# A change to a kernel

A Trainium2 kernel in Tile for eight cores. Each change is traced through the code before it is run; then its result is given, and at the end why.

## The inputs

From the reference program:

~~~python
D_MODEL = 1024
BATCH = 1
SEQ = 256
DEPTH = 2
N_MIXERS = 2
N_RG_LAYERS = (DEPTH + 1) // 2
N_AT_LAYERS = DEPTH // 2
NORM_EPS = 1e-6
LRU_WIDTH = D_MODEL
LRU_N_BLOCKS = 4
LRU_BLOCK_W = LRU_WIDTH // LRU_N_BLOCKS
CONV_WIDTH = 4
LRU_C = 8.0
A_MIN, A_MAX = 0.9, 0.999
ATT_WIDTH = D_MODEL
N_HEADS = 8
HEAD_DIM = ATT_WIDTH // N_HEADS
ROT_DIM = HEAD_DIM // 4
ROPE_THETA = 500000.0
MOBA_BLOCK = 256
MOBA_TOPK = 3
Q_CHUNK = 16
kernel_name = "hybrid_rglru_moba_gated"
_drawn_inputs = setup_float32
def setup_float32(seed: int = 0) -> dict:
    key = jax.random.key(0)
    ks = jax.random.split(key, 20)
    na, nb = N_RG_LAYERS, N_AT_LAYERS
    f32 = jnp.float32
    def nrm(k, shape, fan_in):
        return jax.random.normal(k, shape, f32) * (fan_in ** -0.5)
    a_c = jax.random.uniform(ks[9], (na, LRU_WIDTH), f32, A_MIN, A_MAX)
    a0 = a_c ** (1.0 / LRU_C)
    lam = jnp.log(a0) - jnp.log1p(-a0)
    return {
        "x": jax.random.normal(ks[0], (BATCH, SEQ, D_MODEL), f32),
        "rg_norm": 1.0 + 0.02 * jax.random.normal(ks[1], (na, D_MODEL), f32),
        "rg_w_in": nrm(ks[2], (na, D_MODEL, 2 * LRU_WIDTH), D_MODEL),
        "rg_conv_w": nrm(ks[3], (na, CONV_WIDTH, LRU_WIDTH), CONV_WIDTH),
        "rg_conv_b": 0.01 * jax.random.normal(ks[4], (na, LRU_WIDTH), f32),
        "rg_w_rgate": nrm(ks[5], (na, LRU_N_BLOCKS, LRU_BLOCK_W, LRU_BLOCK_W), LRU_BLOCK_W),
        "rg_b_rgate": 0.01 * jax.random.normal(ks[6], (na, LRU_N_BLOCKS, LRU_BLOCK_W), f32),
        "rg_w_igate": nrm(ks[7], (na, LRU_N_BLOCKS, LRU_BLOCK_W, LRU_BLOCK_W), LRU_BLOCK_W),
        "rg_b_igate": 0.01 * jax.random.normal(ks[8], (na, LRU_N_BLOCKS, LRU_BLOCK_W), f32),
        "rg_lambda": lam,
        "rg_w_out": nrm(ks[10], (na, LRU_WIDTH, D_MODEL), LRU_WIDTH),
        "at_norm": 1.0 + 0.02 * jax.random.normal(ks[11], (nb, D_MODEL), f32),
        "at_w_in": nrm(ks[12], (nb, D_MODEL, 4 * ATT_WIDTH), D_MODEL),
        "at_w_out": nrm(ks[13], (nb, ATT_WIDTH, D_MODEL), ATT_WIDTH),
        "final_norm": 1.0 + 0.02 * jax.random.normal(ks[14], (D_MODEL,), f32),
    }
def setup_float32(seed=0):
    import zlib
    import numpy as np
    out = dict(_drawn_inputs(seed))
    spreads = {}
    factors = {'rg_norm': 6.063,
     'rg_b_rgate': 8.0,
     'rg_b_igate': 8.0,
     'at_norm': 8.0,
     'final_norm': 2.879}
    for name, (base, spread) in spreads.items():
        noise = np.random.default_rng([zlib.crc32(name.encode()), seed]).standard_normal(out[name].shape)
        drawn = base * np.exp(spread * noise) if base else spread * noise
        out[name] = __import__('jax').numpy.asarray(drawn.astype(out[name].dtype))
    for name, factor in factors.items():
        out[name] = (out[name] * factor).astype(out[name].dtype)
    return out
def setup_inputs():
    return {k: jnp.asarray(v).astype(jnp.bfloat16) for k, v in setup_float32(0).items()}
~~~

## The kernel

This version passes the check below.

~~~python
import contextlib
import math
import numpy as np
import concourse.bass as bass
from concourse import mybir
AF = mybir.ActivationFunctionType
OP = mybir.AluOpType
AX = mybir.AxisListType
BF = mybir.dt.bfloat16
F32 = mybir.dt.float32
HF = mybir.dt.float16
ALL8 = ("core_a", "core_b", "hbm")
PAIR = ("core_a", "core_b")
def input_shard_spec():
    return {
        "rg_conv_w": (None, None, PAIR),
        "rg_conv_b": (None, PAIR),
        "rg_w_rgate": (None, PAIR, None, "hbm"),
        "rg_b_rgate": (None, PAIR, "hbm"),
        "rg_w_igate": (None, PAIR, None, "hbm"),
        "rg_b_igate": (None, PAIR, "hbm"),
        "rg_lambda": (None, ALL8),
        "rg_w_out": (None, None, ALL8),
        "at_norm": (None, ALL8),
        "at_w_out": (None, None, ALL8),
        "final_norm": (ALL8,),
    }
def rope_tables():
    pos = np.arange(256, dtype=np.float32)
    inv = np.float32(500000.0) ** (-np.arange(0, 32, 2, dtype=np.float32) / np.float32(32))
    ang = (pos[:, None] * inv[None, :]).astype(np.float32)
    c, s = np.cos(ang).T, np.sin(ang).T
    t = np.zeros((32, 512), np.float32)
    t[0:16, 0:256] = c
    t[16:32, 0:256] = c
    t[0:16, 256:512] = s
    t[16:32, 256:512] = s
    return t
def kernel(tc, ins, outs):
    nc = tc.nc
    out = outs[0]
    x = ins["x"]
    EPS = 1e-6
    ET = mybir.EngineType
    V, S, G, T = nc.vector, nc.scalar, nc.gpsimd, nc.tensor
    rope_d = nc.inline_tensor(rope_tables(), name="rope_tab")
    NLE = "natural_log_exp_and_others"
    EXPS = "exp_and_others"
    with (
        tc.sbuf_pool(name="sb", bufs=1) as sb,
        tc.psum_pool(name="ps", bufs=1) as pp,
        tc.manual_schedule(engines={ET.PE, ET.Activation, ET.DVE, ET.SP, ET.Pool}),
    ):
        def st(shape, dt, name):
            return sb.tile(shape, dt, name=name)
        def pt(shape, dt, name, bank):
            return pp.tile(shape, dt, name=name, tag=f"bank{bank}")
        zw = st([128, 512], BF, "zw")
        V.memset(zw[:], 0.0)
        win = ins["rg_w_in"][0].rearrange("(p k) c -> p k c", k=8)
        wa_src = ins["at_w_in"][0].rearrange("(k p) c -> p k c", p=128)
        xr = [st([128, 1024], BF, f"xr{t}") for t in range(2)]
        nc.sync.dma_start(out=xr[0][:], in_=x[0, 0:128])
        S.dma_start(out=xr[1][:], in_=x[0, 128:256])
        S.preload_act_table_set(NLE)
        lamc, bri, gatc = st([128, 1], BF, "lamc"), st([128, 2], BF, "bri"), st([128, 1], BF, "gatc")
        S.dma_start(out=lamc[:], in_=ins["rg_lambda"][0].unsqueeze(1))
        S.dma_start(out=bri[:, 0:1], in_=ins["rg_b_rgate"][0, 0].unsqueeze(1))
        S.dma_start(out=bri[:, 1:2], in_=ins["rg_b_igate"][0, 0].unsqueeze(1))
        onesb = st([128, 128], BF, "onesb")
        G.memset(onesb[:], 1.0)
        ident = st([128, 128], BF, "ident")
        G.affine_select(ident[:], onesb[:], pattern=[[-1, 128]], compare_op=OP.is_equal, fill=0.0, base=0, channel_multiplier=1)
        prmA = st([5, 256], BF, "prmA")
        gx = st([128, 8], BF, "gx")
        G.dma_start(out=gx[:], in_=ins["rg_norm"][0].rearrange("(p k) -> p k", k=8))
        G.dma_start(out=prmA[0:4, :], in_=ins["rg_conv_w"][0])
        G.dma_start(out=prmA[4:5, :], in_=ins["rg_conv_b"][:, :])
        def pair(shape, dt, name):
            return [st(shape, dt, f"{name}{t}") for t in range(2)]
        y, ye = pair([128, 128], HF, "y"), pair([128, 8, 128], HF, "ye")
        x1g, x1e = pair([128, 128], HF, "x1g"), pair([128, 8, 128], HF, "x1e")
        s1, s1e = st([128, 2], F32, "s1"), st([128, 8, 2], F32, "s1e")
        og, oe = pair([128, 128], HF, "og"), pair([128, 8, 128], HF, "oe")
        fin, fine = pair([128, 128], BF, "fin"), pair([128, 8, 128], BF, "fine")
        s3, s3e = pair([128, 1], F32, "s3"), pair([128, 8, 1], F32, "s3e")
        gfin = st([128, 128], BF, "gfin")
        shared = [b[:] for b in (*ye, *x1e, s1e, *oe, *fine, *s3e)]
        coll = contextlib.ExitStack()
        cc = coll.enter_context(tc.collective(replica_groups=[list(range(8))], shared_outs=shared, sems=11))
        onesf = st([128, 128], F32, "onesf")
        G.memset(onesf[:], 1.0)
        identf = st([128, 128], F32, "identf")
        G.affine_select(identf[:], onesf[:], pattern=[[-1, 128]], compare_op=OP.is_equal, fill=0.0, base=0, channel_multiplier=1)
        epst = st([128, 1], F32, "epst")
        G.memset(epst[:], EPS)
        mhalf = st([128, 2], F32, "mhalf")
        G.memset(mhalf[:], -0.5)
        xb = st([128, 2, 259], HF, "xb")
        G.memset(xb[:, :, 0:3], 0.0)
        pid = nc.sync.partition_id()
        wxb = [st([128, 4, 256], BF, f"wxb{h}") for h in range(2)]
        for h in range(2):
            nc.sync.dma_start(out=wxb[h][:], in_=win[:, 4 * h:4 * h + 4, bass.ds((pid // 2) * 256, 256)])
        wri = st([128, 2, 256], BF, "wri")
        nc.sync.dma_start(out=wri[:, :, 0:128], in_=ins["rg_w_rgate"][0, 0].rearrange("(j p) e -> p j e", p=128))
        nc.sync.dma_start(out=wri[:, :, 128:256], in_=ins["rg_w_igate"][0, 0].rearrange("(j p) e -> p j e", p=128))
        wg = st([128, 8, 128], BF, "wg")
        nc.sync.dma_start(out=wg[:], in_=win[:, :, bass.ds(pid * 128 + 1024, 128)])
        wo1 = st([128, 8, 128], BF, "wo1")
        nc.sync.dma_start(out=wo1[:], in_=ins["rg_w_out"][0].rearrange("(k p) d -> p k d", p=128))
        xc = st([128, 2, 128], BF, "xc")
        nc.sync.dma_start(out=xc[:], in_=x[0].rearrange("(t p) d -> p t d", p=128)[:, :, bass.ds(pid * 128, 128)])
        nc.sync.dma_start(out=gatc[:], in_=ins["at_norm"][0].unsqueeze(1))
        wa = [st([128, 8, 128], BF, f"wa{j}") for j in range(4)]
        wo2 = st([128, 8, 128], BF, "wo2")
        for j in (1, 0):
            nc.sync.dma_start(out=wa[j][:], in_=wa_src[:, :, bass.ds(pid * 128 + 1024 * j, 128)])
        rope = st([32, 512], F32, "rope")
        nc.sync.dma_start(out=rope[:], in_=rope_d[:, :])
        for j in (3, 2):
            nc.sync.dma_start(out=wa[j][:], in_=wa_src[:, :, bass.ds(pid * 128 + 1024 * j, 128)])
        def warm(n, w=None, bank=7):
            dps = pt([128, 512], F32, "warm", bank)
            for _ in range(n):
                T.matmul(dps[:], zw[:, 0:128] if w is None else w, zw[:], start=True, stop=True)
        warm(5)
        xT = st([128, 8, 256], HF, "xT")
        ssq = st([128, 2], F32, "ssq")
        scr = [st([128, 1024], BF, f"scr{t}") for t in range(2)]
        xps = [pt([128, 4, 256], BF, "xTp0", 0), pt([128, 2, 256], BF, "xTp1", 1), pt([128, 2, 256], BF, "xTp2", 7)]
        def xslot(k):
            return xps[max(k // 2 - 1, 0)][:, k % (4 if k < 4 else 2), :]
        for k in range(8):
            T.transpose(xslot(k)[:, 0:128], xr[0][:, k::8], ident[:])
        gxf = st([128, 8], F32, "gxf")
        V.scalar_tensor_tensor(scr[0][:], xr[0][:], 1.0, xr[0][:], OP.mult, OP.mult, accum_out=ssq[:, 0:1])
        V.tensor_copy(gxf[:], gx[:])
        for k in range(8):
            T.transpose(xslot(k)[:, 128:256], xr[1][:, k::8], ident[:])
        S.activation(scr[1][:], xr[1][:], AF.Square, accum_out=ssq[:, 1:2])
        lnms = st([128, 2], F32, "lnms")
        rst1 = st([128, 2], F32, "rst1")
        S.activation(lnms[:], ssq[:], AF.Ln, bias=epst[:], scale=1.0 / 1024)
        S.activation(rst1[:], lnms[:], AF.Exp, scale=-0.5)
        pps = pt([128, 16], BF, "prmp", 6)
        T.transpose(pps[:, 0:5], prmA[:, 0:128], ident[0:5, 0:5])
        T.transpose(pps[:, 6:11], prmA[:, 128:256], ident[0:5, 0:5])
        prm = st([128, 2, 6], F32, "prm")
        for k in range(2):
            V.tensor_scalar(xT[:, k, :], xps[0][:, k, :], gxf[:, k:k + 1], None, OP.mult)
        V.tensor_tensor(xT[:, 2:4, :], xps[0][:, 2:4, :], gxf[:, 2:4].unsqueeze(2).broadcast_to([128, 2, 256]), OP.mult)
        V.tensor_copy(prm[:, 0, 0:5], pps[:, 0:5])
        V.tensor_copy(prm[:, 1, 0:5], pps[:, 6:11])
        V.tensor_tensor(xT[:, 4:6, :], xps[1][:, 0:2, :], gxf[:, 4:6].unsqueeze(2).broadcast_to([128, 2, 256]), OP.mult)
        for k in (6, 7):
            S.activation(xT[:, k, :], xps[2][:, k - 6, :], AF.Copy, scale=gxf[:, k:k + 1])
        lamf, gatf_ = st([128, 1], F32, "lamf"), st([128, 1], F32, "gatf")
        V.tensor_copy(lamf[:], lamc[:])
        lam = lamf[:]
        l4 = st([128, 4], F32, "l4")
        V.tensor_scalar(l4[:, 0:1], lam, -1.0, None, OP.mult)
        V.tensor_tensor(l4[:, 0:1], l4[:, 0:1], lam, OP.min)
        dgc = st([128, 2, 4, 128], HF, "dgc")
        for j in range(2):
            for tap in range(4):
                G.affine_select(dgc[:, j, tap, :], prm[:, j, tap:tap + 1].broadcast_to([128, 128]), pattern=[[-1, 128]], compare_op=OP.is_equal, fill=0.0, base=0, channel_multiplier=1)
        rbp = pt([128, 256], F32, "rB1p", 5)
        rB1 = st([128, 256], F32, "rB1")
        xbp = [pt([128, 256], F32, f"xbp{j}", 2 + j) for j in range(2)]
        for k in range(4):
            for j in range(2):
                T.matmul(xbp[j][:], wxb[0][:, k, j * 128:(j + 1) * 128], xT[:, k, :], start=(k == 0), stop=False)
            if k == 1:
                for t in range(2):
                    T.matmul(rbp[:, t * 128:(t + 1) * 128], rst1[:, t:t + 1].broadcast_to([128, 128]), identf[:], start=True, stop=True)
        S.activation(rB1[:], rbp[:], AF.Copy)
        for j in range(2):
            for n, k in enumerate((6, 7, 4, 5)):
                T.matmul(xbp[j][:], wxb[1][:, k - 4, j * 128:(j + 1) * 128], xT[:, k, :], start=False, stop=(n == 3))
        S.activation(l4[:, 1:2], l4[:, 0:1], AF.Exp)
        S.activation(l4[:, 2:3], l4[:, 1:2], AF.Ln, bias=1.0)
        S.preload_act_table_set(EXPS)
        for j in range(2):
            V.tensor_tensor(xb[:, j, 3:259], xbp[j][:], rB1[:], OP.mult)
        cl = st([128, 2], F32, "cl")
        V.scalar_tensor_tensor(l4[:, 3:4], lam, 0.0, l4[:, 2:3], OP.min, OP.subtract)
        V.tensor_scalar(cl[:, 0:1], l4[:, 3:4], 4.0, None, OP.mult)
        cvp = [pt([128, 256], F32, f"cvp{j}", j) for j in range(2)]
        xcv = st([128, 2, 256], HF, "xcv")
        for j in range(2):
            for tap in range(4):
                T.matmul(cvp[j][:], dgc[:, j, tap, :], xb[:, j, tap:tap + 256], start=(tap == 0), stop=(tap == 3))
        V.tensor_scalar(xcv[:, 0, :], cvp[0][:], prm[:, 0, 4:5], None, OP.add)
        V.tensor_scalar(xcv[:, 1, :], cvp[1][:], prm[:, 1, 4:5], None, OP.add)
        hb = st([128, 2], F32, "hb")
        V.tensor_scalar(hb[:], bri[:], 0.5, None, OP.mult)
        hv = V.partition_id() % 2
        gps = pt([128, 256], F32, "gps", 5)
        for k in range(4):
            T.matmul(gps[:], wg[:, k, :], xT[:, k, :], start=(k == 0), stop=False)
        gp = [pt([128, 256], F32, f"gate{gi}", 2 + gi) for gi in range(2)]
        for gi in range(2):
            for j in range(2):
                T.matmul(gp[gi][:], wri[:, j, gi * 128:(gi + 1) * 128], xcv[:, j, :], start=(j == 0), stop=(j == 1))
        for k in range(4, 8):
            T.matmul(gps[:], wg[:, k, :], xT[:, k, :], start=False, stop=(k == 7))
        tr = st([128, 256], F32, "tr")
        S.activation(tr[:], gp[0][:], AF.Tanh, bias=hb[:, 0:1], scale=0.5)
        ti = st([128, 256], F32, "ti")
        S.activation(ti[:], gp[1][:], AF.Tanh, bias=hb[:, 1:2], scale=0.5)
        a = st([128, 256], F32, "a")
        S.activation(a[:], tr[:], AF.Exp, bias=cl[:, 0:1], scale=cl[:, 0:1])
        gs = st([128, 256], F32, "gs")
        V.scalar_tensor_tensor(gs[:], gps[:], 0.5, rB1[:], OP.mult, OP.mult)
        tg = st([128, 256], F32, "tg")
        S.activation(tg[:], gs[:], AF.Tanh)
        S.preload_act_table_set(NLE)
        a2 = st([128, 256], F32, "a2")
        V.scalar_tensor_tensor(a2[:], a[:], 1.0 - 2.0 ** -24, a[:], OP.min, OP.mult)
        lv = st([128, 256], F32, "lv")
        S.activation(lv[:], a2[:], AF.Ln, bias=1.0, scale=-1.0)
        mu = st([128, 256], F32, "mu")
        S.activation(mu[:], lv[:], AF.Exp, scale=0.5)
        S.preload_act_table_set(EXPS)
        xi = st([128, 256], F32, "xi")
        V.scalar_tensor_tensor(xi[:], ti[:], 1.0, xcv[:, bass.ds(hv, 1), :].rearrange("p o s -> p (o s)"), OP.add, OP.mult)
        sg = st([128, 256], F32, "sg")
        V.scalar_tensor_tensor(sg[:], tg[:], 1.0, gs[:], OP.add, OP.mult)
        fB = st([128, 256], F32, "fB")
        V.tensor_scalar(fB[:], rB1[:], 1.0, None, OP.min)
        rinv = st([128, 2], F32, "rinv")
        V.reciprocal(rinv[:], rst1[:])
        V.tensor_scalar(rinv[:], rinv[:], 1.0, None, OP.max)
        V.tensor_copy(gatf_[:], gatc[:])
        gatf = gatf_[:]
        u = st([128, 256], F32, "u")
        V.scalar_tensor_tensor(u[:], xi[:], 0.5, mu[:], OP.mult, OP.mult)
        mask = st([128, 128], BF, "mask")
        zeros = st([128, 128], F32, "zeros")
        G.memset(zeros[:], 0.0)
        G.affine_select(mask[:], zeros[:], pattern=[[-1, 128]], compare_op=OP.is_ge, fill=-1e30, base=0, channel_multiplier=1)
        rotm = st([32, 32], HF, "rotm")
        G.memset(zeros[0:32, 0:16], -1.0)
        G.affine_select(rotm[:, 0:16], zeros[0:32, 0:16], pattern=[[-1, 16]], compare_op=OP.is_equal, fill=0.0, base=-16, channel_multiplier=1)
        G.affine_select(rotm[:, 16:32], onesf[0:32, 0:16], pattern=[[-1, 16]], compare_op=OP.is_equal, fill=0.0, base=0, channel_multiplier=1)
        nsem = [0]
        def xchg(dst, src):
            i = nsem[0]
            nsem[0] += 1
            inc = cc.remote_dma_broadcast_einops(dst[:], src[:], remote_sem=cc.sems[i], repeat="R p f -> S p R f")
            cc.wait_inc(cc.sems[i], inc, acquire=[dst[:]])
        hs = st([128, 256], F32, "hscan")
        for t in range(2):
            c = slice(t * 128, (t + 1) * 128)
            V.tensor_tensor_scan(hs[:, c], a[:, c], u[:, c], hs[:, 127:128] if t else 0.0, OP.mult, OP.add)
            V.tensor_tensor(y[t][:], hs[:, c], sg[:, c], OP.mult)
            xchg(ye[t], y[t])
        x1p = [pt([128, 128], F32, f"x1p{t}", t) for t in range(2)]
        x2p = [pt([128, 128], F32, f"x2p{t}", (4, 2)[t]) for t in range(2)]
        for t in range(2):
            T.matmul(x1p[t][:], xc[:, t, :], ident[:], start=True, stop=False)
        for t in range(2):
            T.matmul(x2p[t][:], ident[:], xc[:, t, :], start=True, stop=False)
        warm(21)
        sq = pair([128, 128], BF, "sq")
        sqp = pt([128, 2], F32, "sqp", 6)
        for t in range(2):
            c = slice(t * 128, (t + 1) * 128)
            for r in range(8):
                T.matmul(x1p[t][:], wo1[:, r, :], ye[t][:, r, :], start=False, stop=(r == 7))
            V.scalar_tensor_tensor(x1g[t][:], x1p[t][:], gatf, fB[:, c], OP.mult, OP.mult)
            S.activation(sq[t][:], x1p[t][:], AF.Square)
        for t in range(2):
            T.matmul(sqp[:, t:t + 1], sq[t][:], onesb[:, 0:1], start=True, stop=True)
            if t == 0:
                warm(2)
        V.tensor_copy(s1[:], sqp[:])
        xchg(x1e[0], x1g[0])
        xchg(x1e[1], x1g[1])
        xchg(s1e, s1)
        V.memset(wo2[:, 0, 0:1], 0.0)
        nc.sync.dma_start(out=wo2[:], in_=ins["at_w_out"][0].rearrange("(k p) d -> p k d", p=128))
        nc.sync.dma_start(out=gfin[:], in_=ins["final_norm"][:].unsqueeze(0).broadcast_to([128, 128]))
        kq = [pt([128, 2, 128], F32, f"kq{t}", (1, 3)[t]) for t in range(2)]
        kqs = pair([128, 2, 128], HF, "kqs")
        rp = [pt([32, 2, 128], F32, f"rp{t}", 5) for t in range(2)]
        g2p = pt([128, 256], F32, "g2p", 0)
        vp = [pt([128, 128], F32, f"vp{t}", (7, 6)[t]) for t in range(2)]
        rb2p = pt([128, 256], F32, "rB2p", 6)
        ssq2, ms2, rst2, rst2f = (st([128, 2], F32, n) for n in ("ssq2", "ms2", "rst2", "rst2f"))
        rB2 = st([128, 256], F32, "rB2")
        t1, t2 = pair([32, 2, 128], F32, "rt1"), pair([32, 2, 128], F32, "rt2")
        kT = st([128, 256], HF, "kT")
        gs2, tg2, sg2 = st([128, 256], F32, "gs2"), st([128, 256], F32, "tg2"), st([128, 256], F32, "sg2")
        vs = st([128, 2, 128], HF, "vs")
        def k_mm(t):
            for r in range(8):
                T.matmul(kq[t][:, 0, :], wa[1][:, r, :], x1e[t][:, r, :], start=(r == 0), stop=(r == 7))
        def q_mm(t):
            for r in range(8):
                T.matmul(kq[t][:, 1, :], wa[0][:, r, :], x1e[t][:, r, :], start=(r == 0), stop=(r == 7))
        def g2_mm(t):
            c = slice(t * 128, (t + 1) * 128)
            for r in range(8):
                T.matmul(g2p[:, c], wa[3][:, r, :], x1e[t][:, r, :], start=(r == 0), stop=(r == 7))
        def v_mm(t):
            for r in range(8):
                T.matmul(vp[t][:], x1e[t][:, r, :], wa[2][:, r, :], start=(r == 0), stop=(r == 7))
        def rstd2():
            V.tensor_reduce(ssq2[:], s1e[:].rearrange("p r t -> p t r"), AX.X, OP.add)
            G.tensor_scalar(ms2[:], ssq2[:], 1.0 / 1024, EPS, OP.mult, OP.add)
            G.tensor_tensor(rst2[:], ms2[:], mhalf[:], OP.pow)
            V.tensor_tensor(rst2f[:], rst2[:], rinv[:], OP.mult)
        def rB2_mm():
            for t in range(2):
                T.matmul(rb2p[:, t * 128:(t + 1) * 128], rst2f[:, t:t + 1].broadcast_to([128, 128]), identf[:], start=True, stop=True)
        def rot_mm(t):
            T.matmul(rp[t][:], rotm[:], kqs[t][0:32, :, :], start=True, stop=True)
        def cos_sin(t, o):
            return rope[:, o + t * 128:o + t * 128 + 128].unsqueeze(1).broadcast_to([32, 2, 128])
        def rope_cos(t, eng):
            eng.tensor_tensor(t1[t][:], kqs[t][0:32, :, :], cos_sin(t, 0), OP.mult)
        def rope_sin(t):
            V.tensor_tensor(t2[t][:], rp[t][:], cos_sin(t, 256), OP.mult)
        def rope_add(t):
            V.tensor_tensor(kqs[t][0:32, :, :], t1[t][:], t2[t][:], OP.add)
        def k_scale(t):
            c = slice(t * 128, (t + 1) * 128)
            V.scalar_tensor_tensor(kT[:, c], kqs[t][:, 0, :], 1.0 / math.sqrt(128.0), rB2[:, c], OP.mult, OP.mult)
        nms = pair([128, 4], F32, "nm")
        prob = [st([128, 128 * (t + 1)], HF, f"p{t}") for t in range(2)]
        scp = [pt([128, 128 * (t + 1)], F32, f"sc{t}", (1, 3)[t]) for t in range(2)]
        pTs = [st([128, 128 * (t + 1)], HF, f"pTs{t}") for t in range(2)]
        def score_mm(t):
            n = 128 * (t + 1)
            T.matmul(scp[t][:], kqs[t][:, 1, :], kT[:, 0:n], start=True, stop=False)
            T.matmul(scp[t][:, n - 128:n], ident[:], mask[:], start=False, stop=True)
        def row_exp(t):
            S.activation(prob[t][:], scp[t][:], AF.Exp, bias=nms[t][:, 1:2], scale=rst2f[:, t:t + 1], accum_out=nms[t][:, 2:3])
        pTp = [None, None]
        def pT_mm(t):
            pTp[t] = [pt([128, 128], F32, f"pTp{t}{b}", (5, 7)[b]) for b in range(t + 1)]
            for b in range(t + 1):
                T.matmul(pTp[t][b][:], prob[t][:, b * 128:(b + 1) * 128], ident[:], start=True, stop=True)
        rsp = [None, None]
        def rs_mm(t):
            rsp[t] = pt([128, 128], F32, f"rsp{t}", (1, 3)[t])
            T.matmul(rsp[t][:], nms[t][:, 3:4].broadcast_to([128, 128]), identf[:], start=True, stop=True)
        def gate_norm(t):
            c = slice(t * 128, (t + 1) * 128)
            V.tensor_tensor(sg2[:, c], sg2[:, c], rsp[t][:], OP.mult)
        op_ = [None, None]
        def pv_mm(t):
            op_[t] = pt([128, 128], F32, f"op{t}", (0, 1)[t])
            for b in range(t + 1):
                T.matmul(op_[t][:], vs[:, b, :], pTs[t][:, b * 128:(b + 1) * 128], start=(b == 0), stop=(b == t))
        def o_out(t):
            V.tensor_tensor(og[t][:], op_[t][:], sg2[:, t * 128:(t + 1) * 128], OP.mult)
            xchg(oe[t], og[t])
        k_mm(0)
        q_mm(0)
        S.activation(kqs[0][:], kq[0][:], AF.Copy)
        V.tensor_reduce(ssq2[:], s1e[:].rearrange("p r t -> p t r"), AX.X, OP.add)
        G.tensor_scalar(ms2[:], ssq2[:], 1.0 / 1024, EPS, OP.mult, OP.add)
        G.tensor_tensor(rst2[:], ms2[:], mhalf[:], OP.pow)
        k_mm(1)
        rot_mm(0)
        rope_cos(0, V)
        q_mm(1)
        S.activation(kqs[1][:], kq[1][:], AF.Copy)
        V.tensor_tensor(rst2f[:], rst2[:], rinv[:], OP.mult)
        rope_sin(0)
        rope_cos(1, G)
        rope_add(0)
        rB2_mm()
        rot_mm(1)
        S.activation(rB2[:], rb2p[:], AF.Copy)
        g2_mm(0)
        rope_sin(1)
        k_scale(0)
        score_mm(0)
        rope_add(1)
        V.tensor_reduce(nms[0][:, 0:1], scp[0][:], AX.X, OP.max, negate=True)
        k_scale(1)
        V.tensor_tensor(nms[0][:, 1:2], nms[0][:, 0:1], rst2f[:, 0:1], OP.mult)
        row_exp(0)
        g2_mm(1)
        score_mm(1)
        v_mm(0)
        V.scalar_tensor_tensor(gs2[:], g2p[:], 0.5, rB2[:], OP.mult, OP.mult)
        S.activation(tg2[:], gs2[:], AF.Tanh)
        S.activation(vs[:, 0, :], vp[0][:], AF.Copy, scale=rst2f[:, 0:1])
        V.tensor_reduce(nms[1][:, 0:1], scp[1][:], AX.X, OP.max, negate=True)
        pT_mm(0)
        V.reciprocal(nms[0][:, 3:4], nms[0][:, 2:3])
        rs_mm(0)
        V.tensor_tensor(nms[1][:, 1:2], nms[1][:, 0:1], rst2f[:, 1:2], OP.mult)
        row_exp(1)
        v_mm(1)
        V.tensor_copy(pTs[0][:], pTp[0][0][:])
        V.scalar_tensor_tensor(sg2[:], tg2[:], 1.0, gs2[:], OP.add, OP.mult)
        S.activation(vs[:, 1, :], vp[1][:], AF.Copy, scale=rst2f[:, 1:2])
        pv_mm(0)
        gate_norm(0)
        pT_mm(1)
        V.reciprocal(nms[1][:, 3:4], nms[1][:, 2:3])
        rs_mm(1)
        o_out(0)
        V.tensor_copy(pTs[1][:, 128:256], pTp[1][1][:])
        S.activation(pTs[1][:, 0:128], pTp[1][0][:], AF.Copy)
        gate_norm(1)
        pv_mm(1)
        o_out(1)
        for t in range(2):
            for r in range(8):
                T.matmul(x2p[t][:], ye[t][:, r, :], wo1[:, r, :], start=False, stop=False)
        S.preload_act_table_set(NLE)
        for t in range(2):
            c = slice(t * 128, (t + 1) * 128)
            for r in range(8):
                T.matmul(x2p[t][:], oe[t][:, r, :], wo2[:, r, :], start=False, stop=(r == 7))
            V.tensor_tensor(fin[t][:], x2p[t][:], gfin[:], OP.mult)
            S.activation(scr[0][:, 0:128], x2p[t][:], AF.Square, accum_out=s3[t][:])
            xchg(fine[t], fin[t])
            xchg(s3e[t], s3[t])
        coll.close()
        ssq3, l3, r3 = (pair([128, 1], F32, n) for n in ("ssq3", "l3", "r3"))
        o = pair([128, 8, 128], BF, "o")
        for t in range(2):
            V.tensor_reduce(ssq3[t][:], s3e[t][:].rearrange("p r o -> p o r"), AX.X, OP.add)
            S.activation(l3[t][:], ssq3[t][:], AF.Ln, bias=epst[:], scale=1.0 / 1024)
            S.activation(r3[t][:], l3[t][:], AF.Exp, scale=-0.5)
            V.tensor_scalar(o[t][:], fine[t][:], r3[t][:], None, OP.mult)
            (nc.sync, S)[t].dma_start(out=out[0, t * 128:(t + 1) * 128], in_=o[t][:].rearrange("p r d -> p (r d)"))
~~~

## The check

Each version is built for the chip and then run in the instruction-level simulator with its race detector on. The run must end, and the outputs must be finite and agree with the reference within bounds. A version can fail by a data race, a semaphore race, a deadlock, NaN or inf, wrong values, a read of memory that it has not written, or a refusal by the build. The simulator fills memory that was never written with NaN and refuses most reads of bytes that still belong to an earlier tile. Tile gives a tile its slot at its first write; tiles of one tag take their slots in the order in which the code first writes them, while other ready work may be reordered; a deadlock over slots is found when the kernel is built.

## Change 1, to the kernel above

~~~diff
--- before.py
+++ after.py
@@ -3,6 +3,7 @@
 import numpy as np
 import concourse.bass as bass
 from concourse import mybir
+from concourse.replica_groups import get_cc_xor_peer_info
 AF = mybir.ActivationFunctionType
 OP = mybir.AluOpType
 AX = mybir.AxisListType
@@ -82,12 +83,11 @@
         x1g, x1e = pair([128, 128], HF, "x1g"), pair([128, 8, 128], HF, "x1e")
         s1, s1e = st([128, 2], F32, "s1"), st([128, 8, 2], F32, "s1e")
         og, oe = pair([128, 128], HF, "og"), pair([128, 8, 128], HF, "oe")
-        fin, fine = pair([128, 128], BF, "fin"), pair([128, 8, 128], BF, "fine")
-        s3, s3e = pair([128, 1], F32, "s3"), pair([128, 8, 1], F32, "s3e")
+        fine = pair([128, 8, 65], F32, "fine")
         gfin = st([128, 128], BF, "gfin")
-        shared = [b[:] for b in (*ye, *x1e, s1e, *oe, *fine, *s3e)]
+        shared = [b[:] for b in (*ye, *x1e, s1e, *oe, *fine)]
         coll = contextlib.ExitStack()
-        cc = coll.enter_context(tc.collective(replica_groups=[list(range(8))], shared_outs=shared, sems=11))
+        cc = coll.enter_context(tc.collective(replica_groups=[list(range(8))], shared_outs=shared, sems=9))
         onesf = st([128, 128], F32, "onesf")
         G.memset(onesf[:], 1.0)
         identf = st([128, 128], F32, "identf")
@@ -420,16 +420,24 @@
             c = slice(t * 128, (t + 1) * 128)
             for r in range(8):
                 T.matmul(x2p[t][:], oe[t][:, r, :], wo2[:, r, :], start=False, stop=(r == 7))
-            V.tensor_tensor(fin[t][:], x2p[t][:], gfin[:], OP.mult)
-            S.activation(scr[0][:, 0:128], x2p[t][:], AF.Square, accum_out=s3[t][:])
-            xchg(fine[t], fin[t])
-            xchg(s3e[t], s3[t])
+            V.tensor_tensor(fine[t][:, 0, 0:64].bitcast(BF), x2p[t][:], gfin[:], OP.mult)
+            S.activation(scr[0][:, 0:128], x2p[t][:], AF.Square, accum_out=fine[t][:, 0, 64:65])
+        for arm in tc.SwitchCoreId([ET.Pool]):
+            rank, node = arm.logical % 8, int(arm) // 128
+            peers = [get_cc_xor_peer_info(arm.logical - rank + r, r, node_id_4=node) for r in range(8)]
+            for t in range(2):
+                sem = cc.sems[nsem[0] + t]
+                if rank:
+                    to = peers[rank]
+                    cc.remote_dma(fine[t][:, rank, :], fine[t][:, 0, :], remote_sem=sem, pid=to.peer_pid, routing_id=to.peer_routing_id, dma_engine_mask=to.peer_dma_mask)
+                else:
+                    cc.wait_inc(sem, sum(p.peer_dma_mask.bit_count() for p in peers[1:]), acquire=[fine[t][:]])
         coll.close()
         ssq3, l3, r3 = (pair([128, 1], F32, n) for n in ("ssq3", "l3", "r3"))
         o = pair([128, 8, 128], BF, "o")
         for t in range(2):
-            V.tensor_reduce(ssq3[t][:], s3e[t][:].rearrange("p r o -> p o r"), AX.X, OP.add)
+            V.tensor_reduce(ssq3[t][:], fine[t][:, :, 64:65].rearrange("p r o -> p o r"), AX.X, OP.add)
             S.activation(l3[t][:], ssq3[t][:], AF.Ln, bias=epst[:], scale=1.0 / 1024)
             S.activation(r3[t][:], l3[t][:], AF.Exp, scale=-0.5)
-            V.tensor_scalar(o[t][:], fine[t][:], r3[t][:], None, OP.mult)
+            V.tensor_scalar(o[t][:], fine[t][:].bitcast(BF)[:, :, 0:128], r3[t][:], None, OP.mult)
             (nc.sync, S)[t].dma_start(out=out[0, t * 128:(t + 1) * 128], in_=o[t][:].rearrange("p r d -> p (r d)"))
~~~

### Trace

1. The diff, in order.
   - Import hunk: adds `get_cc_xor_peer_info`; touches no memory.
   - Tile hunk: `fin`, `s3` and `s3e` go. `fine` becomes two tiles `[128, 8, 65]` F32, 2080 bytes per partition each. `shared` loses `*s3e`, and `sems=11` becomes `sems=9`.
   - Tail hunk, producers: the product goes to `fine[t][:, 0, 0:64].bitcast(BF)` and the square sum to `fine[t][:, 0, 64:65]`, with `x2p` in banks 4 and 2 as before.
   - Tail hunk, exchange: the four `xchg` calls become a `tc.SwitchCoreId([ET.Pool])` with `cc.remote_dma` in nonzero ranks and `cc.wait_inc` in rank 0.
   - Tail hunk, consumers: `tensor_reduce` reads `fine[t][:, :, 64:65]`, and `tensor_scalar` reads `fine[t][:].bitcast(BF)[:, :, 0:128]`.

2. Space. The old tiles were `fin` 256, `fine` 2048, `s3` 4 and `s3e` 32 bytes per partition per half. The new `fine` takes 2080 per half. The sum per half does not grow, so this closes.

3. Do the bitcast views fit? `fine[t][:, 0, 0:64]` is 64 contiguous F32, 256 bytes, which is 128 BF elements and matches the `[128, 128]` of `x2p[t][:]`. The row `[128, 8, 65]` seen as BF is `[128, 8, 130]`. Elements 0:128 of each slot are the payload and 128:130 are the two halves of the F32 sum. Slot r starts at 260·r bytes, a multiple of four: 0, 260, 1040 for r=4, 1820 for r=7. The Trainium skill's SBUF page asks only that an operand start at a multiple of its element size, so both views are legal. The reader's `[:, :, 64:65]` is exactly the column that `accum_out` writes.

4. Are the two producers legal neighbours? VectorE reads one PSUM input and one SBUF input and writes SBUF. ScalarE reads the same `x2p[t]` and writes its accumulator as `[128, 1]` F32. The two destinations are bytes 0..255 and 256..259, disjoint. Both engines read one PSUM bank, as the old pair did on the same tile, and Tile's same-bank serialization still applies because `x2p[t]` and its two readers are unchanged. Operands close.

5. Is `nsem[0]` 7 when the switch is traced? The calls to `xchg` are `ye` for t=0 and 1 (2), `x1e[0]`, `x1e[1]`, `s1e` (5), then `o_out(0)` and `o_out(1)` (7). The new lines use `cc.sems[7]` and `cc.sems[8]`, the last two of nine. Each has seven senders and one waiter, and no earlier exchange uses it. Closed on index.

6. Does the wait amount match the increments? Rank 0 waits for `sum(p.peer_dma_mask.bit_count() for p in peers[1:])`. The sender of rank r passes `dma_engine_mask=to.peer_dma_mask` with `to = peers[rank]`. So one increment per engine named in each mask would sum to the waited value, using the same masks on both sides. Whether `remote_dma` posts one increment per mask bit is inside the unseen helper. The two expressions agree with each other; no mismatch is visible.

7. Is the peer right? `peers[r]` is built from `arm.logical - rank + r` with xor r. For arm 3: rank 3, base 0, `peers[3]` is core 3 xor 3 = 0. For arm 7: 7 xor 7 = 0. For arm 1: 1 xor 1 = 0. Every sender therefore targets rank 0. The destination expression `fine[t][:, rank, :]` names slot 3 at rank 0 for sender 3. Rank 0 receives slots 1..7 and holds its own in slot 0, so no two writes overlap.

8. Could a remote write meet a local read at rank 0? Rank 0 reads all slots only in the final loop, after the Pool `wait_inc` with `acquire=[fine[t][:]]`. Its only earlier local write is slot 0, which no peer targets. The sender reads slot 0 after the VectorE and ScalarE writes, whose dependency Tile records on `fine[t]`. No race appears at rank 0, and nothing waits in a circle: nonzero arms have no `wait_inc`, and rank 0 waits only for sends that depend on completed earlier exchanges.

9. Who writes slots 1..7 on the other ranks? Take rank 3. Its local writes are `fine[t][:, 0, 0:64].bitcast(BF)` and `fine[t][:, 0, 64:65]`, slot 0 only. Its arm sends to rank 0. Other ranks also send only to rank 0 by step 7. The line `cc.remote_dma(fine[t][:, rank, :], ...)` names slot 3, but the bytes land at the peer. No memset touches `fine`, and its name is used once in the `bufs=1` pool, so nothing earlier fills it under that name. The removed `xchg(fine[t], fin[t])` and `xchg(s3e[t], s3[t])` were what filled all eight slots on all eight cores.

10. Does rank 3 read those slots? The switch ends before `coll.close()`, and the final loop stands outside any arm. So rank 3 executes `V.tensor_reduce(ssq3[t][:], fine[t][:, :, 64:65]...)` over slots 0..7. Slot 0 is finite and slots 1..7 are never written. The simulator fills unwritten memory with NaN, so `ssq3` is NaN, `Ln` and `Exp` carry it to `r3`, and `V.tensor_scalar(o[t][:], ...)` multiplies even its own slot by NaN. All 1024 columns of that core's `out` become NaN. Nothing in the arm skips these lines, and no wait holds ranks 1..7 back.

11. Could the check look at rank 0 alone? At rank 0 the result is right: slot r holds columns 128·r to 128·r+127, the reduction sums eight partial squares, and `out` is complete. The gather is written as if only that output counts. No output placement is printed, and the stated check asks that the outputs be finite and names a read of unwritten memory as a fault. The printed lines give seven cores NaN outputs; selection of core 0 is an unseen possibility that keeps a pass open.

12. Is the failure first seen as a refused read or as NaN? The unwritten slots belong to `fine` itself, not to another live tile, so the refusal for an earlier tile's bytes does not apply. NaN at `ssq3` is the first visible effect.

13. Weighing. The layout, slot order, semaphore indices and rank 0's wait hold as far as printed. The certain fault is the missing delivery to ranks 1..7, met on every schedule at the first `tensor_reduce` after `coll.close()`. The forecast is NaN in the outputs of the nonzero ranks, with a substantial chance of a pass if only rank 0's output is examined.

Verdict before the run: it produces NaN or inf (chance of passing: 42 in 100).

### Result

The version read memory that it had not written, or went out of bounds.

~~~text
concourse.bass_interp.WorkerFailure: Worker process crashed during simulation: 2 (exit code 1), 3 (exit code 1), 4 (exit code 1), 5 (exit code 1), 7 (exit code 1)
Worker 2 raised RuntimeError: Attempt to read data for sbuf tensor fine0_138 (id: 30) accessed memory that's partially uninitialized
(The other workers' errors are in this exception's `raised`, and on stderr.)
~~~

## Trying a fix

Steps 9 and 10 found this. `fine0_138` is `fine[0]`, partially uninitialized because slots 1 to 7 are undelivered on workers 2, 3, 4, 5 and 7, all nonzero ranks. In this fix each rank's packed 65-word row reaches its slot on all eight cores.

~~~diff
--- before.py
+++ after.py
@@ -84,5 +84,5 @@
         s1, s1e = st([128, 2], F32, "s1"), st([128, 8, 2], F32, "s1e")
         og, oe = pair([128, 128], HF, "og"), pair([128, 8, 128], HF, "oe")
-        fine = pair([128, 8, 65], F32, "fine")
+        fin, fine = pair([128, 65], F32, "fin"), pair([128, 8, 65], F32, "fine")
         gfin = st([128, 128], BF, "gfin")
         shared = [b[:] for b in (*ye, *x1e, s1e, *oe, *fine)]
@@ -421,16 +421,7 @@
             for r in range(8):
                 T.matmul(x2p[t][:], oe[t][:, r, :], wo2[:, r, :], start=False, stop=(r == 7))
-            V.tensor_tensor(fine[t][:, 0, 0:64].bitcast(BF), x2p[t][:], gfin[:], OP.mult)
-            S.activation(scr[0][:, 0:128], x2p[t][:], AF.Square, accum_out=fine[t][:, 0, 64:65])
-        for arm in tc.SwitchCoreId([ET.Pool]):
-            rank, node = arm.logical % 8, int(arm) // 128
-            peers = [get_cc_xor_peer_info(arm.logical - rank + r, r, node_id_4=node) for r in range(8)]
-            for t in range(2):
-                sem = cc.sems[nsem[0] + t]
-                if rank:
-                    to = peers[rank]
-                    cc.remote_dma(fine[t][:, rank, :], fine[t][:, 0, :], remote_sem=sem, pid=to.peer_pid, routing_id=to.peer_routing_id, dma_engine_mask=to.peer_dma_mask)
-                else:
-                    cc.wait_inc(sem, sum(p.peer_dma_mask.bit_count() for p in peers[1:]), acquire=[fine[t][:]])
+            V.tensor_tensor(fin[t][:, 0:64].bitcast(BF), x2p[t][:], gfin[:], OP.mult)
+            S.activation(scr[0][:, 0:128], x2p[t][:], AF.Square, accum_out=fin[t][:, 64:65])
+            xchg(fine[t], fin[t])
         coll.close()
         ssq3, l3, r3 = (pair([128, 1], F32, n) for n in ("ssq3", "l3", "r3"))
~~~

Each half now has one packed broadcast that fills all eight slots on every core, and each core's readers wait through `acquire`. Seven earlier exchanges plus two use exactly nine semaphores. The separate source keeps local writes away from slot 0, at 260 bytes per partition per half. The remaining risks are the 65-word row in the broadcast helper and the strided BF view of `fine`, whose reader no worker is shown to have reached; both look legal. Chance of passing: 90 in 100.

The patched version passed the check.

The run confirms that one packed broadcast per half gives every core all the bytes it reads, within nine semaphores; the patched version was not run on a chip. The patch cures the fault and keeps the packed 65-word row. It gives up the gather to rank 0 and the per-core arms, and leaves `get_cc_xor_peer_info` imported but unused. The pass does not show whether the outputs of ranks 1 to 7 are compared.

## Why change 1 failed

The rule is the simulator's and comes from the message: a VectorE read of SBUF bytes never written stops the run. Before the change, `xchg(fine[t], fin[t])` and `xchg(s3e[t], s3[t])` filled all eight slots on every core, and `acquire=[dst[:]]` made each core's reads wait for the delivery. By the code, a chip would read leftover bytes on ranks 1 to 7, and rank 0 would be right if the count of step 6 is; not run.

The trace in hindsight. Step 9 decided it and holds: slots 1 to 7 have no writer outside rank 0. The cause was right, the form of the failure was not.

Step 10, "so `ssq3` is NaN", is false: the read itself is refused. Step 12, "NaN at `ssq3` is the first visible effect", is false for the same reason, and so are step 10's "All 1024 columns of that core's `out` become NaN", step 11's "seven cores NaN outputs" and step 13's "NaN in the outputs": the run stopped at the read.

Step 10, "no wait holds ranks 1..7 back", is inexact: reads after the join do wait for the largest total. On those ranks the join itself pads the count up to it, so the wait brings them no data.

Step 6 left the increment per mask bit to the unseen helper, and the patched version no longer uses the masks. On step 11's doubt about which outputs are compared: the failing run stopped before any comparison, and the patched version delivers to every core. A refused read fails the run whichever output is compared, so that doubt could not keep a pass open.

To carry over. When an all-to-all exchange becomes a gather to one core, list every read after the join that all cores still execute, and check that every byte read has been written on that core, by itself or by a peer, even where its result is not compared.
